# A change to a kernel

A Trainium2 kernel in Tile. Each change is traced through the code before it is run; then its result is given, and at the end why.

## The inputs

From the reference program:

~~~python
D_MODEL = 2048
BATCH = 1
SEQ = 256
DEPTH = 1
PLE_DIM = 256
BLK = 128
EPS = 1e-6
A_HEAD_DIM = 128
A_WIDTH = D_MODEL // 2
A_HEADS = A_WIDTH // A_HEAD_DIM
A_BRANCHES = ((128, 1), (512, 4), (2048, 16))
B_HEAD_DIM = 64
B_WIDTH = D_MODEL - A_WIDTH
B_HEADS = B_WIDTH // B_HEAD_DIM
B_GROUP = 8
B_KV_HEADS = B_HEADS // B_GROUP
B_WINDOW = 128
MIX_WIDTH = A_WIDTH + B_WIDTH
IN_COLS = 3 * A_WIDTH + B_WIDTH + 2 * B_KV_HEADS * B_HEAD_DIM
N_GROUPS = 4
EXPERTS_PER_GROUP = 8
N_EXPERTS = N_GROUPS * EXPERTS_PER_GROUP
TOP_K = 2
D_EXPERT = D_MODEL // 8
kernel_name = "hymba_dilated_sinkswa_hiermoe_ple"
_drawn_inputs = setup_inputs
def setup_inputs(seed: int = 0) -> dict:
    key = jax.random.key(seed)
    ks = jax.random.split(key, 20)
    def nrm(k, shape, scale):
        return jax.random.normal(k, shape, jnp.float32) * scale
    return {
        "x": nrm(ks[0], (BATCH, SEQ, D_MODEL), 1.0),
        "p": nrm(ks[1], (DEPTH, BATCH, SEQ, PLE_DIM), 1.0),
        "w_in": nrm(ks[2], (DEPTH, D_MODEL, IN_COLS), D_MODEL ** -0.5),
        "w_out": nrm(ks[3], (DEPTH, MIX_WIDTH, D_MODEL), MIX_WIDTH ** -0.5),
        "sinks": nrm(ks[4], (DEPTH, B_HEADS), 1.0),
        "g_mix": 1.0 + nrm(ks[5], (DEPTH, D_MODEL), 0.02),
        "g_moe": 1.0 + nrm(ks[6], (DEPTH, D_MODEL), 0.02),
        "g_ple": 1.0 + nrm(ks[7], (DEPTH, D_MODEL), 0.02),
        "g_final": 1.0 + nrm(ks[8], (D_MODEL,), 0.02),
        "w_grp": nrm(ks[9], (DEPTH, D_MODEL, N_GROUPS), D_MODEL ** -0.5),
        "b_grp": nrm(ks[10], (DEPTH, N_GROUPS), 0.01),
        "w_exp": nrm(ks[11], (DEPTH, D_MODEL, N_GROUPS, EXPERTS_PER_GROUP), D_MODEL ** -0.5),
        "b_exp": nrm(ks[12], (DEPTH, N_GROUPS, EXPERTS_PER_GROUP), 0.01),
        "w_gate": nrm(ks[13], (DEPTH, N_EXPERTS, D_MODEL, D_EXPERT), D_MODEL ** -0.5),
        "w_up": nrm(ks[14], (DEPTH, N_EXPERTS, D_MODEL, D_EXPERT), D_MODEL ** -0.5),
        "w_down": nrm(ks[15], (DEPTH, N_EXPERTS, D_EXPERT, D_MODEL), D_EXPERT ** -0.5),
        "w_ple": nrm(ks[16], (DEPTH, PLE_DIM, D_MODEL), PLE_DIM ** -0.5),
        "w_ple_gate": nrm(ks[17], (DEPTH, D_MODEL, D_MODEL), D_MODEL ** -0.5),
    }
def setup_inputs(seed=0):
    import zlib
    import numpy as np
    out = dict(_drawn_inputs(seed))
    spreads = {}
    factors = {'g_ple': 39.959, 'g_final': 8.194, 'b_grp': 5.384, 'b_exp': 4.703}
    for name, (base, spread) in spreads.items():
        noise = np.random.default_rng([zlib.crc32(name.encode()), seed]).standard_normal(out[name].shape)
        drawn = base * np.exp(spread * noise) if base else spread * noise
        out[name] = __import__('jax').numpy.asarray(drawn.astype(out[name].dtype))
    for name, factor in factors.items():
        out[name] = (out[name] * factor).astype(out[name].dtype)
    return out
~~~

## The kernel

This version passes the check below. Parts that the changes do not touch are left out, as marked.

~~~python
import math
import numpy as np
import concourse.bass as bass
import concourse.tile as tile
from concourse import bacc, bass_utils, mybir
from concourse._compat import with_exitstack
from concourse.masks import make_identity
F32 = mybir.dt.float32
F32R = mybir.dt.float32r
BF16 = mybir.dt.bfloat16
I32 = mybir.dt.int32
U32 = mybir.dt.uint32
AF = mybir.ActivationFunctionType
ALU = mybir.AluOpType
AX = mybir.AxisListType
PSUM = bass.MemoryType.PSUM
P = 128
S = 256
D = 2048
NT = 2
NC = D // P
IN_COLS = 4352
AH = 8
BH = 16
BP = BH // 2
NG = 4
EPG = 8
NE = NG * EPG
GW = 8
NL = GW + NE
DE = 256
CAP = 32
PLE = 256
EPS = 1e-6
BIG = 1.0e30
DELAYS = (0, 2, 4, 5, 6)
CUT = (0, 0, 0, 4, 6)
W4 = 4
ON_V = (6, 7)
CUT_G = ()
LOOK = 4
SECOND = (0, 1)
BLOCKS = ((0, 512), (512, 512), (1024, 512), (1536, 256), (1792, 256))
CHUNK = [b // P for b, _ in BLOCKS]
WARM = (1, 1)
START = (6, 8)
PACE = ((0,) + (2,) * 7, (0,) + (2,) * 7, (2, 4, 4, 4), (4, 3, 1, 0))
QA, KA, VA, QB, KB = 0, 1024, 2048, 3072, 4096
class Ring:
    def __init__(self, nc):
        self.nc, self.slots, self.turn = nc, [], 0
    def grow(self, pool, n):
        self.slots += [[self.turn + 0.5, pool] for _ in range(n)]
    def tile(self, shape, name, dtype=F32, keep=False):
        self.turn += 1
        slot = min(self.slots, key=lambda s: s[0])
        slot[0] = math.inf if keep else self.turn
        self.last = slot
        return slot[1].tile(shape, dtype, name=name, tag="w")
    def load(self, view, shape, name):
        w = self.tile(shape, name)
        self.nc.sync.dma_start(w, view)
        return w
@with_exitstack
def layer(ctx, tc, T, out):
    nc = tc.nc
    V, A, G, PE = nc.vector, nc.scalar, nc.gpsimd, nc.tensor
    x = T["x"][0]
    w_in = T["w_in"][0]
    w_out = T["w_out"][0]
    const = ctx.enter_context(tc.tile_pool(name="const", bufs=1))
    ident = const.tile([P, P], F32, name="ident")
    ones = const.tile([P, P], F32, name="ones")
    eps = const.tile([P, 1], F32, name="eps")
    iota0 = const.tile([P, NE], F32, name="iota0")
    iota1 = const.tile([P, NE], F32, name="iota1")
    ones_b = const.tile([P, P], BF16, name="ones_b")
    triu_b = const.tile([P, P], BF16, name="triu_b")
    gmoe = const.tile([P, NC], F32, name="gmoe")
    gmoe_r = const.tile([P, NC], F32, name="gmoe_r")
    wcomb = const.tile([P, NT, NE], F32, name="wcomb")
    rank = const.tile([P, NT, NE], F32, name="rank")
    rstd1 = const.tile([P, NT], F32, name="rstd1")
    cnt_i = const.tile([P, 1], I32, name="cnt_i")
    sel = const.tile([P, P], F32, name="sel")
    brt = const.tile([P, NL], F32, name="brt")
    ss4 = const.tile([P, NT, 4], F32, name="ss4")
    hpool = ctx.enter_context(tc.tile_pool(name="hpool", bufs=1))
    h = hpool.tile([P, NT, D], F32, name="h")
    h_flat = h.rearrange("p t d -> p (t d)")
    ring1 = ctx.enter_context(tc.tile_pool(name="ring1", bufs=3))
    ring = Ring(nc)
    ring.grow(ring1, 3)
    pool_mix = tc.tile_pool(name="mix", bufs=1, reuse_waits="tile")
    mix = pool_mix.__enter__()
    mix_hi = mix.tile([P, NC, S], F32R, name="mix_hi")
    mix_lo = mix.tile([P, NC, S], F32R, name="mix_lo")
    gmix = mix.tile([P, NC], F32, name="gmix")
    sink = mix.tile([P, BH], F32, name="sink")
    nsink = mix.tile([P, BH], F32, name="nsink")
    wr = mix.tile([P, NC * NL + 96 - NL], F32, name="wr")
    wr_v = wr[:, 0 : NC * NL].rearrange("p (b c n) -> p b c n", b=4, c=4)
    def rows4(v):
        return v.rearrange("(b p c) -> p b c", b=4, c=4)
    make_identity(nc, ident)
    G.memset(ones, 1.0)
    A.dma_start(gmix.rearrange("p (b c) -> p b c", b=4), rows4(T["g_mix"][0]))
    w_in_v = w_in.rearrange("(b p c) n -> p b c n", b=4, c=4)
    first = [ring.tile([P, 2, 4, 512], "w") for _ in range(2)]
    def load_x(b):
        cs = slice(b * 512, (b + 1) * 512)
        for t in range(NT):
            nc.sync.dma_start(h[:, t, cs], x[t * P : (t + 1) * P, cs])
    for b in range(4):
        load_x(b)
        nc.sync.dma_start(first[b // 2][:, b % 2], w_in_v[:, b, :, QB : QB + 512])
    G.dma_start(sink, T["sinks"].to_broadcast([P, BH]))
    G.dma_start(gmoe, T["g_moe"][0].rearrange("(p c) -> p c", c=NC))
    G.dma_start(gmoe_r.rearrange("p (b c) -> p b c", b=4), rows4(T["g_moe"][0]))
    G.dma_start(brt[:, 0:NG], T["b_grp"].to_broadcast([P, NG]))
    G.dma_start(brt[:, GW:NL], T["b_exp"].rearrange("o g e -> o (g e)").to_broadcast([P, NE]))
    V.memset(eps, EPS)
    V.memset(brt[:, NG:GW], -BIG)
    def router_setup():
        G.memset(wr[:, NC * NL :], 0.0)
        G.memset(wr_v[:, :, :, NG:GW], 0.0)
        for b in range(4):
            rows = slice(b * 512, (b + 1) * 512)
            nc.sync.dma_start(wr_v[:, b, :, 0:NG], T["w_grp"][0][rows].rearrange("(p c) g -> p c g", c=4))
            nc.sync.dma_start(wr_v[:, b, :, GW:NL], T["w_exp"][0][rows].rearrange("(p c) g e -> p c (g e)", c=4))
        triu = qkv.tile([P, P], F32, name="triu", tag="bias", bufs=4)
        G.memset(triu, 1.0)
        G.affine_select(triu, triu, [[1, P]], ALU.is_ge, 0.0, base=0, channel_multiplier=-1)
        G.iota(iota0, [[1, NE]], base=0, channel_multiplier=0, allow_small_or_imprecise_dtypes=True)
        G.iota(iota1, [[1, NE]], base=1, channel_multiplier=0, allow_small_or_imprecise_dtypes=True)
        G.memset(sel, 0.0)
        for j in range(4):
            G.affine_select(sel[:, 0:32], sel[:, 0:32], [[1, 32]], ALU.not_equal, 1.0, base=32 * j, channel_multiplier=-1)
        V.tensor_copy(ones_b, ones)
        V.tensor_copy(triu_b, triu)
        wv = wr_v.rearrange("p b c n -> p (b c) n")
        V.tensor_tensor(wv, wv, gmoe_r.unsqueeze(2).to_broadcast([P, NC, NL]), ALU.mult)
    pool_split = tc.tile_pool(name="split", bufs=4, reuse_waits="tile")
    split = pool_split.__enter__()
    pool_qkv = tc.tile_pool(name="qkv", bufs=1, reuse_waits="tile")
    qkv = pool_qkv.__enter__()
    pool_xn = tc.tile_pool(name="xn", bufs=1, side="right", reuse_waits="tile")
    xn = pool_xn.__enter__()
    xn_hi = xn.tile([P, NC, S], F32R, name="xn_hi")
    xn_lo = xn.tile([P, NC, S], F32R, name="xn_lo")
    pool_mm = tc.tile_pool(name="ps_mm", bufs=2, space=PSUM, reuse_waits="tile")
    ps_mm = pool_mm.__enter__()
    pool_at = tc.tile_pool(name="ps_at", bufs=1, space=PSUM, reuse_waits="tile")
    ps_at = pool_at.__enter__()
    dist = qkv.tile([P, 2 * P], F32, name="dist")
    nlc_a = qkv.tile([P, 2 * P], F32, name="nlc_a")
    nlc_b = qkv.tile([P, 2 * P], F32, name="nlc_b")
    def distance_tables():
        di = qkv.tile([P, 2 * P], I32, name="di", tag="bias", bufs=4)
        m4 = qkv.tile([P, 2 * P], I32, name="m4", tag="bias", bufs=4)
        cc = qkv.tile([P, 2 * P], F32, name="cc", tag="bias", bufs=4)
        tmp = qkv.tile([P, 2 * P], F32, name="tmp", tag="bias", bufs=4)
        G.iota(dist, [[-1, 2 * P]], base=P, channel_multiplier=1, allow_small_or_imprecise_dtypes=True)
        G.iota(di, [[-1, 2 * P]], base=P, channel_multiplier=1)
        G.memset(nlc_b, 0.0)
        G.affine_select(nlc_b, nlc_b, [[-1, 2 * P]], ALU.is_ge, BIG, base=P, channel_multiplier=1)
        G.affine_select(nlc_b, nlc_b, [[1, 2 * P]], ALU.is_ge, BIG, base=-1, channel_multiplier=-1)
        V.tensor_scalar(cc, dist, float(P), None, ALU.is_le)
# ... lines 169 to 178 left out
    ssq = mix.tile([P, NT, 4], F32, name="ssq")
    rstd0 = mix.tile([P, NT], F32, name="rstd0")
    rb = qkv.tile([P, S], F32, name="rb")
    def x_block(b):
        h_v = h[:, :, b * 512 : (b + 1) * 512].rearrange("p t (q c) -> p t c q", c=4)
        for c in range(0, 4, 2):
            tp = ps_at.tile([P, 2, S], F32, name="tp", tag="S", bufs=2)
# ... lines 186 to 196 left out
    def x_squares(b):
        for t in range(NT):
            jk = qkv.tile([P, 512], F32, name="jk", tag="tt", bufs=2)
            hb = h[:, t, b * 512 : (b + 1) * 512]
            if t:
                V.tensor_tensor_reduce(jk, hb, hb, 1.0, 0.0, ALU.mult, ALU.add, ssq[:, t, b : b + 1])
            else:
                A.activation(jk, hb, AF.Square, accum_out=ssq[:, t, b : b + 1])
    def input_factor():
        V.tensor_reduce(rstd0, ssq, AX.X, ALU.add)
        A.activation(rstd0, rstd0, AF.Sqrt, bias=eps, scale=1.0 / D)
        V.reciprocal(rstd0, rstd0)
    def input_factor_rows():
        tp = ps_at.tile([P, 2, S], F32, name="tp", tag="S", bufs=2)
        for t in range(NT):
            rc = qkv.tile([P, P], F32, name="rc", tag="bias", bufs=4)
            V.tensor_scalar(rc, ones, rstd0[:, t : t + 1], None, ALU.mult)
            PE.matmul(tp[:, 0, t * P : (t + 1) * P], rc, ident, start=(t == 0), stop=True, skip_group_check=True)
        V.tensor_copy(rb, tp[:, 0, :])
    def split_w(wv, n):
        wh = split.tile([P, 512], F32R, name="wh", tag="wh")
        wl = split.tile([P, 512], F32R, name="wl", tag="wl")
        A.activation(wh[:, :n], wv, AF.Copy)
        V.tensor_tensor(wl[:, :n], wv, wh[:, :n].bitcast(F32), ALU.subtract)
        return wh, wl
    def chunk(ps, c, whl, n, token_major):
        wh, wl = whl
        if token_major:
            for t in range(NT):
# ... lines 226 to 230 left out
                PE.matmul(o, xl, wh[:, :n], start=False, stop=(c == NC - 1), skip_group_check=True)
        else:
            for f in range(n // P):
                o = ps[:, f * S : (f + 1) * S]
                fh = wh[:, f * P : (f + 1) * P]
                fl = wl[:, f * P : (f + 1) * P]
                PE.matmul(o, fh, xn_hi[:, c, :], start=(c == 0 and f % 2 == 0), stop=False, skip_group_check=True)
                PE.matmul(o, fh, xn_lo[:, c, :], start=False, stop=False, skip_group_check=True)
                PE.matmul(o, fl, xn_hi[:, c, :], start=False, stop=(c == NC - 1), skip_group_check=True)
    def load_columns(col, n, b0, nb):
        w = ring.tile([P, nb, 4, n], "w")
        for b in range(nb):
            nc.sync.dma_start(w[:, b], w_in_v[:, b0 + b, :, col : col + n])
        return w
    def projection(col, n, token_major, w=None, ahead=()):
        ps = ps_mm.tile([P, 1024], F32, name="ps", tag="mm")
        nb = 2 if n == 512 else 4
        ahead = list(ahead)
        for b0 in range(0, 4, nb):
            w = w if w is not None and b0 == 0 else load_columns(col, n, b0, nb)
            for k in range(4 * nb):
                whl = ahead.pop(0) if ahead else split_w(w[:, k // 4, k % 4, :], n)
                chunk(ps, 4 * b0 + k, whl, n, token_major)
        return ps
    def scaled(dst, ps, scale):
        n = dst.shape[1]
        V.scalar_tensor_tensor(
            dst, ps, scale, rb.unsqueeze(1).to_broadcast([P, n, S]), ALU.mult, ALU.mult
        )
    kpad = qkv.tile([P, 2, 2, S], F32, name="kpad")
    vb = qkv.tile([P, NT, P], F32, name="vb")
    qb = qkv.tile([P, BP, S], F32, name="qb")
    with tc.manual_schedule():
        ps = ps_mm.tile([P, 1024], F32, name="ps", tag="mm")
        def cut(n):
            return split_w(first[n // 8][:, n // 4 % 2, n % 4, :], 512)
        idle = ps_at.tile([P, 512], F32, name="idle", tag="O")
# ... lines 268 to 274 left out
        for n in range(NC):
            chunk(ps, n, ahead.pop(0), 512, False)
            if n + 3 < NC:
                ahead.append(cut(n + 3))
            else:
                ahead.append(split_w(kv_w[:, 0, n + 3 - NC, :], 256))
            if n in (0, 4, 8):
# ... lines 282 to 293 left out
    vbt = qkv.tile([P, S], F32, name="vbt")
    V.tensor_tensor(vbt, ps[:, S : 2 * S], rb, ALU.mult)
    tp = ps_at.tile([P, 2, S], F32, name="tp", tag="S", bufs=2)
    for t in range(NT):
        PE.transpose(tp[:, 0, t * P : (t + 1) * P], vbt[:, t * P : (t + 1) * P], ident)
    A.copy(vb.rearrange("p t d -> p (t d)"), tp[:, 0, :])
    V.tensor_scalar(nsink, sink, -1.0, None, ALU.mult)
    distance_tables()
    def head_bias(slope, nlc):
        nb = qkv.tile([P, 2 * P], F32, name="nb", tag="bias", bufs=4)
        G.tensor_scalar(nb, dist, slope, None, ALU.mult)
        G.tensor_tensor(nb, nb, nlc, ALU.add)
        return nb
    def normalise(pr, den, n):
        rec = qkv.tile([P, 4], F32, name="rec", tag="rec", bufs=3)
        V.reciprocal(rec[:, : 2 * n], den[:, : 2 * n])
        for i in range(n):
            V.tensor_scalar(pr[:, i, 0:P], pr[:, i, 0:P], rec[:, 2 * i : 2 * i + 1], None, ALU.mult)
            V.tensor_scalar(pr[:, i, P:384], pr[:, i, P:384], rec[:, 2 * i + 1 : 2 * i + 2], None, ALU.mult)
    def masked_exp(tt, pr, i, s0, s1, nb, first, nm, den):
        V.tensor_tensor_reduce(tt[:, i, 0:P], s0, nb[:, P : 2 * P], 1.0, first, ALU.add, ALU.min, nm[:, 2 * i : 2 * i + 1])
        V.tensor_tensor_reduce(tt[:, i, P:384], s1, nb, 1.0, first, ALU.add, ALU.min, nm[:, 2 * i + 1 : 2 * i + 2])
        A.activation(pr[:, i, 0:P], tt[:, i, 0:P], AF.Exp, bias=nm[:, 2 * i : 2 * i + 1], scale=-1.0, accum_out=den[:, 2 * i : 2 * i + 1])
        A.activation(pr[:, i, P:384], tt[:, i, P:384], AF.Exp, bias=nm[:, 2 * i + 1 : 2 * i + 2], scale=-1.0, accum_out=den[:, 2 * i + 1 : 2 * i + 2])
    def probs_t(pr, i):
        tp = ps_at.tile([P, 512], F32, name="tpp", tag="T")
        for b in range(3):
            PE.transpose(tp[:, b * P : (b + 1) * P], pr[:, i, b * P : (b + 1) * P], ident)
        pt = qkv.tile([P, 384], F32, name="pt", tag="pt", bufs=3)
        A.copy(pt, tp[:, 0:384])
        return pt
    def put_mixed(kc, o):
        A.activation(mix_hi[:, kc, :], o, AF.Copy)
        V.tensor_tensor(mix_lo[:, kc, :], o, mix_hi[:, kc, :].bitcast(F32), ALU.subtract)
    def head_a(hd, q, k, v, i):
        s = ps_at.tile([P, 512], F32, name="s", tag="S", bufs=2)
# ... lines 330 to 332 left out
        tt = qkv.tile([P, 2, 384], F32, name="tt", tag="tt", bufs=2)
        nm = qkv.tile([P, 4], F32, name="nm", tag="nm", bufs=3)
        den = qkv.tile([P, 4], F32, name="den", tag="den", bufs=3)
# ... lines 336 to 338 left out
        o = ps_at.tile([P, 512], F32, name="o", tag="O")
# ... lines 340 to 342 left out
    def pair_b(j):
        kv = j // 4
        s0 = ps_at.tile([P, 512], F32, name="s0", tag="S", bufs=2)
        s1 = ps_at.tile([P, 512], F32, name="s1", tag="S", bufs=2)
        PE.matmul(s0[:, 0:S].rearrange("p (i k) -> p i k", i=2), qb[:, j, 0:P], kpad[:, kv, :, 0:P], start=True, stop=True)
        PE.matmul(s1, qb[:, j, P:S], kpad[:, kv].rearrange("p i k -> p (i k)"), start=True, stop=True)
        tt = qkv.tile([P, 2, 384], F32, name="tt", tag="tt", bufs=2)
        nm = qkv.tile([P, 4], F32, name="nm", tag="nm", bufs=3)
        den = qkv.tile([P, 4], F32, name="den", tag="den", bufs=3)
        es = qkv.tile([P, 4], F32, name="es", tag="es", bufs=3)
# ... lines 353 to 363 left out
        o = ps_at.tile([P, 512], F32, name="o", tag="O")
# ... lines 365 to 370 left out
    def proj_fm(col, dst, scale):
        scaled(dst, projection(col, 512, False).rearrange("p (f s) -> p f s", f=4), scale)
    proj_fm(QB + 512, qb[:, 4:8, :], -(64.0 ** -0.5))
    for half in range(2):
        qa = qkv.tile([P, 4, S], F32, name="qa", tag="qa", bufs=2)
        ka = qkv.tile([P, 4, S], F32, name="ka", tag="ka", bufs=2)
        va = qkv.tile([P, NT, 512], F32, name="va", tag="va", bufs=1)
        pairs = iter(range(BP) if half == 0 else ())
        for _, j in zip(range(3), pairs):
            pair_b(j)
# ... lines 381 to 395 left out
    ring.grow(ctx.enter_context(tc.tile_pool(name="ring2", bufs=2, side="right", reuse_waits="tile")), 2)
    pool_qkv.__exit__(None, None, None)
    ring.grow(ctx.enter_context(tc.tile_pool(name="ring3", bufs=3, side="right", reuse_waits="tile")), 3)
    lg = ps_at.tile([P, 512], F32, name="lg", tag="O")
    work = tc.tile_pool(name="work", bufs=1, reuse_waits="tile")
    wk = work.__enter__()
    w_out_v = w_out.rearrange("(k p) n -> p k n", p=P)
    for cb in range(4):
        ps = ps_mm.tile([P, 1024], F32, name="ps", tag="mm")
# ... lines 405 to 416 left out
        for t in range(NT):
# ... lines 418 to 420 left out
            tp = ps_at.tile([P, 4, P], F32, name="tp", tag="S", bufs=2)
            for c in range(4):
                PE.transpose(tp[:, c, :], hb_v[:, c, :], ident)
            jk = ps_at.tile([P, 512], F32, name="jk", tag="T")
            if t:
                V.tensor_tensor_reduce(jk, hb, hb, 1.0, 0.0, ALU.mult, ALU.add, ss4[:, t, cb : cb + 1])
            else:
                A.activation(jk, hb, AF.Square, accum_out=ss4[:, t, cb : cb + 1])
            ht = wk.tile([P, 4, P], F32, name="ht", tag="ht", bufs=3)
            A.copy(ht, tp)
            for c in range(4):
                PE.matmul(
                    lg[:, t * 96 : (t + 1) * 96], ht[:, c, :], wr[:, (4 * cb + c) * NL : (4 * cb + c) * NL + 96],
                    start=(cb == 0 and c == 0 and t == 0), stop=(cb == 3 and c == 3), skip_group_check=True,
                )
        if cb == 2:
# ... lines 437 to 440 left out
    ha = ctx.enter_context(tc.tile_pool(name="hacc", bufs=1, reuse_waits="tile"))
    hid_all = ha.tile([P, NE, 2, CAP], F32, name="hid_all")
    acc = [ha.tile([P, NT, 512], F32, name="acc0")]
    ring.grow(ctx.enter_context(tc.tile_pool(name="ring4", bufs=2, reuse_waits="tile")), 2)
    pool_exs = tc.tile_pool(name="exs", bufs=1, reuse_waits="tile")
    exs = pool_exs.__enter__()
    pool_ex = tc.tile_pool(name="ex", bufs=1, reuse_waits="tile")
    exq = pool_ex.__enter__()
    ss = const.tile([P, NT], F32, name="ss")
    V.tensor_reduce(ss, ss4, AX.X, ALU.add)
    A.activation(rstd1, ss, AF.Sqrt, bias=eps, scale=1.0 / D)
    V.reciprocal(rstd1, rstd1)
    spare = hid_all[:, 8:16].rearrange("p e c r -> p (e c r)")
    L = spare[:, 0 : NT * NL].rearrange("p (t n) -> p t n", t=NT)
# ... lines 455 to 458 left out
    gix = const.tile([P, NT, 8], U32, name="gix")
    eix = const.tile([P, NT, 8], U32, name="eix")
    ohg = const.tile([P, NT, NG], F32, name="ohg")
    M = const.tile([P, NT, NE], BF16, name="M")
# ... lines 463 to 467 left out
    psk = ctx.enter_context(tc.tile_pool(name="ps_ks", bufs=1, space=PSUM, reuse_waits="tile"))
    pool_pe = tc.tile_pool(name="ps_ex", bufs=2, space=PSUM, reuse_waits="tile")
    pse = pool_pe.__enter__()
    def busy(v, n):
        idle = psk.tile([P, 512], F32, name="idle", tag="tp")
        for _ in range(n):
            PE.matmul(idle[0:32, :], v, h[:, 0, 0:512], start=True, stop=True)
# ... lines 475 to 496 left out
    cu = psk.tile([P, 512], F32, name="cu", tag="dn")
# ... lines 498 to 500 left out
    pg = const.tile([P, NT], F32, name="pg")
    ngm = const.tile([P, NT], F32, name="ngm")
    w1 = const.tile([P, NT], F32, name="w1")
    w2 = const.tile([P, NT], F32, name="w2")
    ex = const.tile([P, NT], F32, name="ex")
    cmax = const.tile([P, 1], F32, name="cmax")
# ... lines 507 to 531 left out
    def spread(v, t, g):
        return v[:, t, 4 * g : 4 * g + 4].unsqueeze(2).to_broadcast([P, 4, CAP])
    def take(steps, n):
        for _ in zip(range(n), steps):
            pass
    agenda = []
    clock = [0]
    def gather(g, xg):
        gr = exq.tile([P, NT, P], F32, name="gr", tag="gr")
        for t in range(NT):
            V.tensor_tensor(gr[:, t, :].rearrange("p (e r) -> p e r", e=4), spread(rank, t, g), io4, ALU.is_equal)
            V.tensor_scalar(gr[:, t, :], gr[:, t, :], rstd1[:, t : t + 1], None, ALU.mult)
        for c in range(0, NC, 4):
            px = pse.tile([P, 4, P], F32, name="px", tag="px")
            for k in range(4):
                for t in range(NT):
                    PE.matmul(px[:, k, :], h_v[:, t, c + k, :], gr[:, t, :], start=(k == 0 and t == 0), stop=(t == 1), skip_group_check=True)
            V.tensor_tensor(xg[:, c : c + 4, :], px, gmoe[:, c : c + 4].unsqueeze(2).to_broadcast([P, 4, P]), ALU.mult)
            yield
    def gather_first(xg):
        gr = exs.tile([P, NT, CAP], F32, name="gr0", tag="pw")
        rows = acc[0][:, 1, :]
        ps = pse.tile([P, 512], F32, name="px0", tag="px")
        tp = pse.tile([P, 4, P], F32, name="px1", tag="px")
# ... lines 556 to 563 left out
        ps_v, rows_v = (v.rearrange("p (q c) -> p c q", c=4) for v in (ps, rows))
        A.copy(rows_v[:, 0:2, :], ps_v[:, 0:2, :])
        V.tensor_copy(rows_v[:, 2:4, :], ps_v[:, 2:4, :])
        for c in range(4):
# ... lines 568 to 575 left out
    def load_expert(e):
        ws = []
        for name, v in (("wg", w_gate[e]), ("wu", w_up[e])):
            w = ring.tile([P, NC, DE], name)
            if e:
                nc.sync.dma_start(w, v.rearrange("(p c) f -> p c f", c=NC))
            else:
                nc.sync.dma_start(w.rearrange("p (b c) f -> p b c f", b=4), v.rearrange("(b p c) f -> p b c f", b=4, c=4))
            ws.append(w)
        return ws
    def hidden(e, xg):
        q = e % 4
        ws = load_expert(e)
        gu = pse.tile([P, 2, DE], F32, name="gu", tag="gu")
        gs = exq.tile([P, 2, DE], F32, name="gs", tag="gs")
        gt = psk.tile([P, 4, P], F32, name="gt", tag="tp")
        for k, i in [(k, i) for k in range(2) for i in range(4)]:
            for j in range(4):
                c = 4 * i + j if e else 4 * j + i
                PE.matmul(
                    gu[32 * j : 32 * j + 32, k, :], xg[:, c, 32 * q : 32 * q + 32] if e else xg[:, i, j, :], ws[k][:, c, :],
                    start=(i == 0 and k == 0), stop=(i == 3), skip_group_check=True,
                )
            if i == 3:
                if k:
                    V.tensor_copy(gs[:, k, :], gu[:, k, :])
                else:
                    A.copy(gs[:, k, :], gu[:, k, :])
            yield
        for k in range(2):
            for c in range(2):
                PE.matmul(
                    gt[:, 2 * k + c, :], gs[:, k, :].rearrange("p (q c) -> p c q", c=2)[:, c, :], sel,
                    start=(k == 0 and c == 0), stop=True, skip_group_check=True,
                )
        hid = hid_all[:, e]
        A.activation(hid, gt[:, 0:2, 0:CAP], AF.Silu)
        V.tensor_tensor(hid, gt[:, 2:4, 0:CAP], hid, ALU.mult)
    def load_down(g, b):
        w = ring.tile([P, 2, 4, 512], "wd")
        for c in range(2):
            nc.sync.dma_start(
                w[:, c], w_down[4 * g : 4 * g + 4].rearrange("e (p c) d -> c p e d", c=2)[c, :, :, 512 * b : 512 * b + 512]
            )
        return w
    def place_weights(g, gw):
        for t in range(NT):
            gv = gw[:, t, :].rearrange("p (e r) -> p e r", e=4)
            V.tensor_tensor(gv, spread(rank, t, g), io4, ALU.is_equal)
            V.tensor_tensor(gv, gv, spread(wcomb, t, g), ALU.mult)
        return gw
    def places(g, pw):
        gw = place_weights(g, exs.tile([P, NT, P], F32, name="gw", tag="gw"))
        tp = psk.tile([P, 512], F32, name="tpw", tag="tp")
        for t in range(NT):
            PE.transpose(tp[:, t * P : (t + 1) * P], gw[:, t, :], ident)
        A.copy(pw, tp[:, 0:S])
    def products(dn, g, wd):
        for c in range(2):
            for q in range(4):
                PE.matmul(
                    dn[32 * q : 32 * q + 32, :], hid_all[:, 4 * g + q, c, :], wd[:, c, q, :],
                    start=(c == 0), stop=(c == 1),
                )
    def down(g, wd, y):
        dn = psk.tile([P, 512], F32, name="dn", tag="dn")
        products(dn, g, wd)
        A.copy(y, dn)
    def spread_rows(g, b, y, pw):
        for t in range(NT):
            sc = psk.tile([P, 512], F32, name="sc", tag="sc", bufs=2)
            PE.matmul(sc, pw[:, t * P : (t + 1) * P], y, start=True, stop=True)
            a = acc[b][:, t, :]
            V.tensor_tensor(a, h[:, t, 0:512] if g == 0 and b == 0 else a, sc, ALU.add)
    def overflow():
        wov = hid_all[:, NE - 1].rearrange("p t e -> p t e")
        V.tensor_scalar(wov, rank, float(CAP), None, ALU.is_gt)
        V.tensor_tensor(wov, wov, wcomb, ALU.mult)
        for t in range(NT):
            mt = exq.tile([P, NC, P], F32, name="mt", tag="xg")
            for c in range(NC):
                px = pse.tile([P, P], F32, name="pxm", tag="px")
                sc = exs.tile([P, P], F32, name="scm", tag="gw")
# ... lines 659 to 661 left out
            with tc.For_i(0, NE, 1) as i:
                we = w1[:, 0:1]
                V.tensor_copy(we, wov[:, t, bass.ds(i, 1)])
                gu = pse.tile([P, 2, DE], F32, name="guf", tag="gu")
                for c in range(0, NC, 2):
                    for k, src in enumerate((w_gate, w_up)):
                        w = exs.tile([P, 2, DE], F32, name="wf", tag="y")
# ... lines 669 to 671 left out
                hf = exq.tile([P, DE], F32, name="hf", tag="gr")
# ... lines 673 to 675 left out
                tp = psk.tile([P, 512], F32, name="tpf", tag="tp")
                for c in range(2):
                    PE.transpose(tp[:, c * P : (c + 1) * P], hf.rearrange("p (q c) -> p c q", c=2)[:, c, :], ident)
                hft = exs.tile([P, 2, P], F32, name="hft", tag="gw")
                V.tensor_copy(hft.rearrange("p c t -> p (c t)"), tp[:, 0:S])
                for j in range(8):
                    wd = exs.tile([P, 2, DE], F32, name="wdf", tag="y")
                    nc.sync.dma_start(wd, w_down[bass.ds(i, 1)].rearrange("o (p c) d -> p (o c) d", c=2)[:, :, DE * j : DE * j + DE])
                    sc = psk.tile([P, 512], F32, name="scf", tag="sc", bufs=2)
                    for c in range(2):
                        PE.matmul(sc[:, 0:DE], hft[:, c, :], wd[:, c, :], start=(c == 0), stop=(c == 1))
                    hb = acc[j // 2][:, t, DE * (j % 2) : DE * (j % 2) + DE]
                    V.tensor_tensor(hb, hb, sc[:, 0:DE], ALU.add)
    def embedding():
        pin = late[:, D : 2 * D - 512].rearrange("p (t d) -> p t d", t=NT)[:, :, 0:PLE]
        pt = late[:, 2 * D - 512 :].rearrange("p (c t) -> p c t", c=2)
        wple = ring.tile([P, 2, D], "wple", keep=True)
        slot = ring.last
        nc.sync.dma_start(pin, T["p"][0, 0].rearrange("(t q) d -> q t d", q=P))
        nc.sync.dma_start(wple, T["w_ple"][0].rearrange("(q c) n -> q c n", c=2))
        pin_v = pin.rearrange("p t (q c) -> p t c q", c=2)
        px = psk.tile([P, 2, S], F32, name="pxp", tag="sc", bufs=2)
        for c in range(2):
            for t in range(NT):
                PE.transpose(px[:, c, t * P : (t + 1) * P], pin_v[:, t, c, :], ident)
        A.copy(pt, px)
        for n in range(8):
            t, j = n % 2, n // 2
            sc = psk.tile([P, 512], F32, name="scp", tag="sc", bufs=2)
            for c in range(2):
                PE.matmul(sc, pt[:, c, t * P : (t + 1) * P], wple[:, c, 512 * j : 512 * j + 512], start=(c == 0), stop=(c == 1))
            A.copy(emb[:, j // 2, t, 512 * (j % 2) : 512 * (j % 2) + 512], sc)
            if n == 7:
                slot[0] = ring.turn
            yield
    def load_gain():
        for (base, n), first in zip(BLOCKS, CHUNK):
            c = n // P
            G.dma_start(gple[:, first : first + c], T["g_ple"][0][base : base + n].rearrange("(p c) -> p c", c=c))
    for g in range(n_groups):
        if g == n_groups - 1:
            rest = ring.tile([P, 4, NT, 512], "acc", keep=True)
# ... lines 718 to 723 left out
        xg = exq.tile([P, NC, P], F32, name="xg", tag="xg")
# ... lines 725 to 730 left out
        if g == 2:
            late = ring.tile([P, 2 * D], "late", keep=True)
            emb = ring.tile([P, 2, NT, 1024], "emb", keep=True)
            blocks = embedding()
            load_gain()
        for q in range(4):
            if g or q:
                take(hidden(4 * g + q, xg), 9)
            if g in (2, 3):
                next(blocks)
        wd = load_down(g, 0)
        if g == 0:
            weights()
        pw = exs.tile([P, S], F32, name="pw", tag="pw")
        places(g, pw)
        y = exs.tile([P, 512], F32, name="y", tag="y")
        down(g, wd, y)
        spread_rows(g, 0, y, pw)
    pool_pe.__exit__(None, None, None)
    pool_ex.__exit__(None, None, None)
    pool_exs.__exit__(None, None, None)
    fin = ctx.enter_context(tc.tile_pool(name="fin", bufs=1, reuse_waits="tile"))
    split = ctx.enter_context(tc.tile_pool(name="split2", bufs=3, reuse_waits="tile"))
    psf = ctx.enter_context(tc.tile_pool(name="ps_fin", bufs=2, space=PSUM, reuse_waits="tile"))
    n_hi = ring.tile([P, NC, S], "n_hi", F32R, True)
    n_lo = ring.tile([P, NC, S], "n_lo", F32R, True)
    gfin = late[:, 0:D]
    z = h
    ss4 = fin.tile([P, NT, 4], F32, name="ss4f")
    ss5 = fin.tile([P, NT, len(BLOCKS)], F32, name="ss5")
    rstd2 = fin.tile([P, NT], F32, name="rstd2")
    def block(b):
        base, n = BLOCKS[b]
        return acc[base // 512][:, :, base % 512 : base % 512 + n]
    def operand(b):
        chunks = BLOCKS[b][1] // P
        a_v = block(b).rearrange("p t (q c) -> p t c q", c=chunks)
        for c in range(0, chunks, 2):
            tp = psk.tile([P, 2, S], F32, name="tpn", tag=("tp", "sc")[c // 2], bufs=1 + c // 2)
# ... lines 770 to 781 left out
    def squares(b):
        for t in range(NT):
            jk = split.tile([P, 512], F32, name="jk", tag="wl")
            A.activation(jk[:, : BLOCKS[b][1]], block(b)[:, t, :], AF.Square, accum_out=ss5[:, t, b : b + 1])
    def load_gate(b, part):
        base, n = BLOCKS[b]
        chunks = n // P
        width = 4096 // chunks
        rows = T["w_ple_gate"][0][base : base + n].rearrange("(q c) n -> q c n", c=chunks)
        w = ring.tile([P, chunks, width], "wpg", F32, True)
        slot = ring.last
        if b == len(BLOCKS) - 1:
            for cb in range(4):
                nc.sync.dma_start(w[:, :, cols(cb)], rows[:, :, cols(cb)])
            return w, slot
        for c in range(0, chunks, chunks // 2):
            cs = slice(c, c + chunks // 2)
            nc.sync.dma_start(w[:, cs], rows[:, cs, part * width : (part + 1) * width])
        return w, slot
    def gate_part(o, t, n, whl, start, stop):
        nh = n_hi[:, n, t * P : (t + 1) * P]
        nl = n_lo[:, n, t * P : (t + 1) * P]
        PE.matmul(o, nh, whl[0], start=start, stop=False, skip_group_check=True)
        PE.matmul(o, nh, whl[1], start=False, stop=False, skip_group_check=True)
        PE.matmul(o, nl, whl[0], start=False, stop=stop, skip_group_check=True)
    def cols(cb):
        return slice(cb * 512, (cb + 1) * 512)
    def cuts():
        for b in range(len(BLOCKS) - 1):
            chunks = BLOCKS[b][1] // P
            for part in range(chunks // 2):
                w, slot = load_gate(b, part)
                for n in range(8):
                    i, k = n // chunks, n % chunks
                    if b == len(BLOCKS) - 2:
                        i = (i + 2) % 4
                    whl = split_w(w[:, k, 512 * i : 512 * i + 512], 512)
# ... lines 819 to 821 left out
    def last_cuts(w):
        w_hi = ring.tile([P, 8, 512], "w_hi", F32R, True)
        w_lo = ring.tile([P, 8, 512], "w_lo", F32R, True)
        for n in range(8):
            wv = w[:, n % 2, 512 * (n // 2) : 512 * (n // 2) + 512]
            A.activation(w_hi[:, n, :], wv, AF.Copy)
            (G if n in CUT_G else V).tensor_tensor(w_lo[:, n, :], wv, w_hi[:, n, :].bitcast(F32), ALU.subtract)
            yield w_hi[:, n, :], w_lo[:, n, :]
    class Ahead:
        def __init__(self, pieces, n):
            self.pieces, self.n, self.ready = pieces, n, []
        def look(self, n):
            while len(self.ready) < n:
                p = next(self.pieces, None)
                if p is None:
                    break
                self.ready.append(p)
        def next(self):
            self.look(self.n + 1)
            return self.ready.pop(0)
    def gate(pieces):
        for b in range(len(BLOCKS) - 1):
            chunks = BLOCKS[b][1] // P
            for cb in range(4) if b < len(BLOCKS) - 2 else (2, 3, 0, 1):
                ps = psf.tile([P, 1024], F32, name="ps", tag="mm")
                for k in range(chunks):
                    whl = pieces.next()
                    for t in range(NT):
                        gate_part(ps[:, t * 512 : (t + 1) * 512], t, CHUNK[b] + k, whl, k == 0, k == chunks - 1)
                    if k == chunks - 1:
                        zb = z[:, :, cols(cb)]
                        pv = ps.rearrange("p (t n) -> p t n", t=NT)
                        if b:
                            if b == len(BLOCKS) - 2 and cb < 2:
                                held_ps[cb] = pv
                                zb = (pv, zb)
                            else:
                                zb = (zb, zb)
                            V.tensor_tensor(zb[0], pv, zb[1], ALU.add)
                        else:
                            A.copy(zb, pv)
                    yield
    def at(delay, f):
        agenda.append((clock[0] + delay, len(agenda), f))
    def tick(n):
        clock[0] += n
        for due in sorted(a for a in agenda if 0 <= a[0] <= clock[0]):
            due[2]()
            agenda[due[1]] = (-1, due[1], None)
    def factor(dst, ss, n):
        V.tensor_reduce(dst, ss, AX.X, ALU.add)
        V.tensor_scalar(dst, dst, 1.0 / D, EPS, ALU.mult, ALU.add)
        G.tensor_tensor(dst, dst, mhalf, ALU.pow)
    def finish(t, cb, ps):
        i = 4 * t + cb
        sg = late[:, D + 512 * (i % 4) : D + 512 * (i % 4) + 512]
        eb = emb[:, cb // 2, t, 512 * (cb % 2) : 512 * (cb % 2) + 512]
        a = acc[cb][:, t, :]
        E = V if i in ON_V else G
        d = DELAYS
        at(d[0], lambda: A.activation(sg, ps, AF.Sigmoid, scale=rstd2[:, t : t + 1]))
        at(d[1 if E is V else 0], lambda: E.tensor_tensor(sg, sg, eb, ALU.mult))
        at(d[2], lambda: V.tensor_tensor(a, a, sg, ALU.add))
        at(d[3], lambda: A.activation(sg, a, AF.Square, accum_out=ss4[:, t, cb : cb + 1]))
        if cb == 3:
            at(d[4], lambda: finish_rows(t))
    def finish_rows(t):
        r = fin.tile([P, 1], F32, name="r", tag="r", bufs=2)
        factor(r, ss4[:, t, :], 1)
        for cb in range(4):
            o = z[:, t, cols(cb)]
            V.scalar_tensor_tensor(o, acc[cb][:, t, :], r, gfin[:, cols(cb)], ALU.mult, ALU.mult)
            nc.sync.dma_start(out[t * P : (t + 1) * P, cols(cb)], o)
    def last_operand(t, tp):
        a_v = block(4)[:, t, :].rearrange("p (q c) -> p c q", c=2)
        for k in range(2):
            PE.transpose(tp[:, t, k, :], a_v[:, k, :], ident)
        ts = slice(t * P, (t + 1) * P)
        for k in range(2):
            n = CHUNK[4] + k
            A.activation(n_hi[:, n, ts], tp[:, t, k, :], AF.Copy, scale=gple[:, n : n + 1])
        for k in range(2):
            n = CHUNK[4] + k
            V.scalar_tensor_tensor(
                n_lo[:, n, ts], tp[:, t, k, :], gple[:, n : n + 1], n_hi[:, n, ts].bitcast(F32), ALU.mult, ALU.subtract
            )
        jk = split.tile([P, 512], F32, name="jk", tag="wl")
        A.activation(jk[:, : BLOCKS[4][1]], block(4)[:, t, :], AF.Square, accum_out=ss5[:, t, 4:5])
        factor(rstd2[:, t : t + 1], ss5[:, t, :], 1)
    def bank(t, cb, tag):
        ps = psk.tile([P, 512], F32, name="ps", tag=tag, bufs=2 if tag == "sc" else 1)
        PE.matmul(ps, n_hi[0:1, 0, 0:P], n_hi[0:1, 0:2, :].rearrange("p c t -> p (c t)"), start=True, stop=True)
        A.copy(ps, z[:, t, cols(cb)])
        return ps
    nc.sync.dma_start(late[0:1, D:], T["g_final"].unsqueeze(0))
    for j in range(4):
        tp = psk.tile([P, 512], F32, name="tpg", tag="sc", bufs=2)
        PE.matmul(tp, ones[0:1, :], late[0:1, D + 512 * j : D + 512 * j + 512], start=True, stop=True)
        A.copy(gfin[:, 512 * j : 512 * j + 512], tp)
    A.activation(rstd2[:, 0:1], eps, AF.Sigmoid)
    wrow = brt[:, NC : NC + n_groups]
    mhalf = brt[:, NC + n_groups : NC + n_groups + 1]
    G.memset(mhalf, -0.5)
    held_ps = {}
    held = [v[:, 12:16, :][:, g % 4, :] for v in (n_hi, n_lo) for g in range(4)]
    pw_all = {g: late[:, D + 256 * i : D + 256 * i + 256] for i, g in enumerate((0, 1, 4, 5))}
    y_all = late[:, D + 1024 : D + 1536]
    def whole(gs, b):
        return b == len(BLOCKS) - 1 and gs[0] in pw_all
    y_hi = fin.tile([P, 512], F32R, name="y_hi")
    y_lo = fin.tile([P, 512], F32R, name="y_lo")
    def weigh(g):
        gw = place_weights(g, late[:, D + 1536 : D + 1792].rearrange("p (t q) -> p t q", t=NT))
        yield
        tp = psk.tile([P, 512], F32, name="tpw", tag="sc", bufs=2)
        for t in range(NT):
            PE.transpose(tp[:, t * P : (t + 1) * P], gw[:, t, :], ident)
        V.tensor_reduce(wrow[:, g : g + 1], tp[:, 0:S], AX.X, ALU.add)
        V.tensor_scalar(held[g], tp[:, 0:S], 0.0, None, ALU.is_gt)
        if g in pw_all:
            A.copy(pw_all[g], tp[:, 0:S])
        yield
    def load_rows(gs, b):
        base, n = BLOCKS[b]
        w = ring.tile([P, 2, 4 * len(gs), n], "wd")
        for c in range(2):
            nc.sync.dma_start(
                w[:, c],
                w_down[4 * gs[0] : 4 * gs[-1] + 4].rearrange("e (p c) d -> c p e d", c=2)[c, :, :, base : base + n],
            )
        return w
    def down_rows(gs, b, wd, tag):
        n = BLOCKS[b][1]
        dn = psk.tile([P, 512], F32, name="dn", tag=tag)
        parts = [slice(n * j, n * j + n) for j in range(len(gs))]
        for j, g in enumerate(gs):
            products(dn[:, parts[j]], g, wd[:, :, 4 * j : 4 * j + 4, :])
        if whole(gs, b):
            A.copy(y_all, dn)
            return
        for part, g in zip(parts, gs):
            w = wrow[:, g : g + 1]
            A.activation(y_hi[:, part], dn[:, part], AF.Copy, scale=w)
            V.scalar_tensor_tensor(y_lo[:, part], dn[:, part], w, y_hi[:, part].bitcast(F32), ALU.mult, ALU.subtract)
    def add_rows(gs, b, final=False):
        n = BLOCKS[b][1]
        ab = block(b)
        for t in range(0, NT, 512 // n):
            sc = psk.tile([P, 512], F32, name="sc", tag="sc", bufs=2)
            ts = range(t, t + 512 // n)
            for i, u in enumerate(ts):
                o = sc[:, n * i : n * i + n]
                terms = [
                    (rows, y, n * j)
                    for j, g in enumerate(gs)
                    for rows, y in (((pw_all[g], y_all),) if whole(gs, b) else ((held[g], y_hi), (held[g], y_lo)))
                ]
                for j, (rows, y, lo) in enumerate(terms):
                    PE.matmul(
                        o, rows[:, u * P : (u + 1) * P], y[:, lo : lo + n],
                        start=(j == 0), stop=(j == len(terms) - 1), skip_group_check=True,
                    )
            if final:
                for i in range(NT):
                    V.tensor_tensor(ab[:, i, :], ab[:, i, :], sc[:, n * i : n * i + n], ALU.add)
                return
            a = ab[:, t : t + 512 // n, :]
            V.tensor_tensor(a, a, sc.rearrange("p (t n) -> p t n", n=n), ALU.add)
    take(weigh(0), 2)
    with tc.manual_schedule():
        pieces = Ahead(cuts(), 2)
        steps = gate(pieces)
        for b in range(1, len(BLOCKS)):
            op = operand(b - 1)
            if b < 3:
                units = [(g,) for g in range(n_groups)]
            else:
                units = [(g, g + 1) for g in ((0, 2, 4, 6) if b == 3 else (2, 6, 0, 4))]
            for u, gs in enumerate(units):
                if b == 4 and u == W4:
                    last = Ahead(last_cuts(load_gate(4, 0)[0]), 0)
                wd = load_rows(gs, b)
                if b == 4 and u == 3 and W4 == 4:
                    last = Ahead(last_cuts(load_gate(4, 0)[0]), 0)
                if b == 1 and u < 7:
                    nxt = weigh(u + 1)
                    take(nxt, 1)
                if b == 4 and u == 3:
                    take(steps, 99)
                    bank_a = bank(0, 2, "dn")
                    bank_b = bank(0, 3, "sc")
                    last.look(CUT[3])
                down_rows(gs, b, wd, ("dn", "tp")[u % 2])
                if u == 0:
                    for _ in range(2):
                        take(op, 1)
                        take(steps, b > 1)
                take(steps, PACE[b - 1][u])
                if u == 1:
                    squares(b - 1)
                if b == 4 and W4 <= u < 3:
                    last.look(CUT[u])
                if b == 1 and u < 7:
                    take(nxt, 1)
                add_rows(gs, b, b == 4 and u == 3)
        last.look(CUT[4])
        tp = psk.tile([P, NT, 2, P], F32, name="tpn", tag="tp")
        last_operand(0, tp)
        banks = {(0, 2): bank_a, (0, 3): bank_b}
        for t in range(NT):
            for cb in range(4):
                if t == 0:
                    last.look(min(8, 2 * cb + LOOK))
                if (t, cb) == SECOND:
                    last_operand(1, tp)
                if (t, cb) == (0, 3):
                    banks[1, 2] = bank(1, 2, "sc")
                if (t, cb) == (1, 1):
                    banks[1, 3] = bank(1, 3, "dn")
                ps = held_ps[cb][:, t, :] if cb < 2 else banks[t, cb]
                for k in range(2):
                    gate_part(ps, t, 14 + k, last.ready[2 * cb + k], False, k == 1)
                    tick(1)
                finish(t, cb, ps)
        tick(99)
NAMES = (
    "x", "p", "w_in", "w_out", "sinks", "g_mix", "g_moe", "g_ple", "g_final", "w_grp", "b_grp",
    "w_exp", "b_exp", "w_gate", "w_up", "w_down", "w_ple", "w_ple_gate",
)
def kernel(**inputs):
    arrays = {f"in_{n}_dram": np.ascontiguousarray(inputs[n]) for n in NAMES}
    nc = bacc.Bacc("TRN2", target_bir_lowering=False, num_devices=1)
    T = {
        n: nc.dram_tensor(f"in_{n}_dram", arrays[f"in_{n}_dram"].shape, F32, kind="ExternalInput").ap()
        for n in NAMES
    }
    out = nc.dram_tensor("out_0_dram", (1, S, D), F32, kind="ExternalOutput").ap()
    with tile.TileContext(nc) as tc:
        layer(tc, T, out[0])
    r = bass_utils.run_bass_kernel_spmd(nc, [arrays], core_ids=[0])
    return r.results[0]["out_0_dram"]
~~~

## The check

Each version is built for the chip and then run in the instruction-level simulator with its race detector on. The run must end, and the outputs must be finite and agree with the reference within bounds. A version can fail by a data race, a semaphore race, a deadlock, NaN or inf, wrong values, a read of memory that it has not written, or a refusal by the build. The simulator fills memory that was never written with NaN and refuses most reads of bytes that still belong to an earlier tile. Tile gives a tile its slot at its first write; tiles of one tag take their slots in the order in which the code first writes them, while other ready work may be reordered; a deadlock over slots is found when the kernel is built. The race detector takes semaphore waits and drains, with what follows from them, as order. Queue order serves between TensorE's matmuls and transposes, except in the row-tile case below; on another engine it does not order a compute instruction's write after an earlier compute instruction's read, whatever the distance. It also counts as data races, when nothing orders them, two engines on one PSUM bank and 32-partition quadrant, reads included; two matmuls from different row tiles of one tiling mode into one bank and quadrant; and two Pool instructions in which different Q7 cores both read or both write the same 16 partitions, the cores being counted from each operand's start partition. A wait on an engine's compute instruction covers its earlier compute instructions. Most reads of SBUF or PSUM bytes last written under another tensor's name are refused, padding included.

## Change 1, to the kernel above

~~~diff
--- before.py
+++ after.py
@@ -34,8 +34,9 @@
 EPS = 1e-6
 BIG = 1.0e30
 DELAYS = (0, 2, 4, 5, 6)
-CUT = (0, 0, 0, 4, 6)
-W4 = 4
+CUT = (2, 6)
+UNITS = (((0, 1), (2, 3), (4, 5), (6, 7)), ((2, 3), (6, 7), (0, 1), (4,), (5,)))
+W4 = 5
 ON_V = (6, 7)
 CUT_G = ()
 LOOK = 4
@@ -44,7 +45,7 @@
 CHUNK = [b // P for b, _ in BLOCKS]
 WARM = (1, 1)
 START = (6, 8)
-PACE = ((0,) + (2,) * 7, (0,) + (2,) * 7, (2, 4, 4, 4), (4, 3, 1, 0))
+PACE = ((0,) + (2,) * 7, (0,) + (2,) * 7, (2, 4, 4, 4), (4, 3, 1, 0, 0))
 QA, KA, VA, QB, KB = 0, 1024, 2048, 3072, 4096
 class Ring:
     def __init__(self, nc):
@@ -957,7 +958,7 @@
         for j, g in enumerate(gs):
             products(dn[:, parts[j]], g, wd[:, :, 4 * j : 4 * j + 4, :])
         if whole(gs, b):
-            A.copy(y_all, dn)
+            A.copy(y_all[:, : n * len(gs)], dn[:, : n * len(gs)])
             return
         for part, g in zip(parts, gs):
             w = wrow[:, g : g + 1]
@@ -996,22 +997,23 @@
             if b < 3:
                 units = [(g,) for g in range(n_groups)]
             else:
-                units = [(g, g + 1) for g in ((0, 2, 4, 6) if b == 3 else (2, 6, 0, 4))]
+                units = UNITS[b - 3]
             for u, gs in enumerate(units):
                 if b == 4 and u == W4:
                     last = Ahead(last_cuts(load_gate(4, 0)[0]), 0)
+                final = b == 4 and u == len(units) - 1
                 wd = load_rows(gs, b)
-                if b == 4 and u == 3 and W4 == 4:
+                if final and W4 == len(units):
                     last = Ahead(last_cuts(load_gate(4, 0)[0]), 0)
                 if b == 1 and u < 7:
                     nxt = weigh(u + 1)
                     take(nxt, 1)
-                if b == 4 and u == 3:
+                if final:
                     take(steps, 99)
                     bank_a = bank(0, 2, "dn")
                     bank_b = bank(0, 3, "sc")
-                    last.look(CUT[3])
-                down_rows(gs, b, wd, ("dn", "tp")[u % 2])
+                    last.look(CUT[0])
+                down_rows(gs, b, wd, ("tp", "dn")[(len(units) - 1 - u) % 2])
                 if u == 0:
                     for _ in range(2):
                         take(op, 1)
@@ -1019,12 +1021,10 @@
                 take(steps, PACE[b - 1][u])
                 if u == 1:
                     squares(b - 1)
-                if b == 4 and W4 <= u < 3:
-                    last.look(CUT[u])
                 if b == 1 and u < 7:
                     take(nxt, 1)
-                add_rows(gs, b, b == 4 and u == 3)
-        last.look(CUT[4])
+                add_rows(gs, b, final)
+        last.look(CUT[1])
         tp = psk.tile([P, NT, 2, P], F32, name="tpn", tag="tp")
         last_operand(0, tp)
         banks = {(0, 2): bank_a, (0, 3): bank_b}
~~~

### Trace

1. The hunks in order.
- `CUT` shrinks to `(2, 6)`; `UNITS` is new; `W4 = 5`. They touch the lookahead into `w_hi`/`w_lo` and the group order of blocks 3 and 4.
- `PACE[3]` gains a fifth entry, 0. It touches the steps of `gate`.
- `down_rows` copies `dn[:, : n * len(gs)]` into the same columns of `y_all`.
- `units = UNITS[b - 3]`: block 3 keeps its four pairs; block 4 gets (2,3), (6,7), (0,1), (4,), (5,).
- `final` replaces `u == 3`; the PSUM tag becomes `("tp", "dn")[(len(units) - 1 - u) % 2]`.
- The mid-loop `last.look(CUT[u])` goes, and the other looks use `CUT[0]` and `CUT[1]`.

2. Constants and indices. The printed uses of `CUT` are `CUT[0]` and `CUT[1]`, both in range. `PACE[3]` has 5 entries for u = 0..4. With W4 = 5, `u == W4` never holds, while `final and W4 == len(units)` holds at u = 4, so `last` is made exactly once, before `last.look(CUT[0])`. The indices close.

3. Is the gate complete before its banks are used? `gate` has 16 + 16 + 16 + 8 = 56 steps. Block 1 takes 14, block 2 takes 2 + 14 = 16, block 3 takes 2 + 14 = 16, so 46 are done. Block 4 takes 2 + 4 at u=0, 3 at u=1, 1 at u=2: 56. At u=4, `take(steps, 99)` only exhausts the generator. `held_ps[0]` and `held_ps[1]` are set by steps 53 and 55, and z columns 2 and 3 by steps 49 and 51, before `bank(0, 2, "dn")` reads z. Closed.

4. Tags. For 8 or 4 units, u=0 gives index 1, "dn", and the last gives "tp", the same as `("dn", "tp")[u % 2]`. Block 4 now runs tp, dn, tp, dn, tp. Block 3 ended on tp, so u=0 of block 4 reuses that bank directly; the earlier dn was read out by `A.activation` and `V.scalar_tensor_tensor` inside its own `down_rows`. Then `operand(3)` has two chunks, so one `tpn` with tag "tp": it is created by `take(op, 1)`, after `down_rows` for u=0 has issued both readers of its bank. No reader stands later in the code than the write that needs the slot. It costs waiting, not a cycle.

5. The last unit. u=3 uses "dn", emptied by `A.copy(y_all[:, : ...], ...)`. At u=4 `bank_a` takes "dn" and holds it; `down_rows` uses "tp", a different bank. Had the old formula stayed, u=4 would have wanted "dn" while `bank_a` is live until the tail; the new index avoids that. After u=4's copy, `tp` of the tail takes "tp". `bank_b` holds one "sc", the final `sc` uses the other and is read by the V adds before `bank(1, 2, "sc")`. A released slot is then available; the extra `sc` of u=3 is also read by V before `bank_b`. Closed.

6. Ring slots. Ten slots are grown; `rest`, `late`, `emb`, `n_hi`, `n_lo` keep five. The release inside `cuts` is left out, so the worst case is that the block-3 gate slot is never released. Then block 4 has four slots: wd0, wd1, wd2, wd3 fill them, wd4 takes wd0's, the last gate weights wd1's, `w_hi` wd2's, `w_lo` wd3's. Every one of those `wd` tiles is last read in the `products` of units 0..3, all earlier in the code than u=4's `load_rows`, `load_gate` and first `look`. With the release there is one more slot, also last read by step 53 at u=1. No deadlock either way. wd for (4,) is 2·4·256·4 = 8192 bytes, below the 16384 of others in that tag, so space does not grow.

7. Single-group indexing. For gs=(4,), `load_rows` reads `w_down[16:20]`, four experts, into `w[:, c]` of [P, 4, 256]. `parts` is one slice 0:256; `products` takes `wd[:, :, 0:4, :]`. Each quadrant q gets start at c=0 and stop at c=1. Only columns 0..255 of `dn` are written, and only those are copied: the old whole-bank copy would have read unwritten columns. gs=(5,) reads experts 20..23 likewise.

8. `add_rows` for (4,): `range(0, 2, 2)` gives t=0, ts = 0, 1. `terms` is `(pw_all[4], y_all, 0)`, reading `y_all[:, 0:256]`, just written. Both halves of `sc` are written, with one start-and-stop matmul each; the second start clears bits only, as the Trainium skill's PSUM page states, and nothing accumulates further. The V add reads both halves. For (5,) `final` adds each half to `ab[:, i, :]`. All legal: V and A with one PSUM input, fp32.

9. Does u=4 overwrite `y_all` before u=3's matmuls read it? The A copy is a later write to the same `late` tile; the read/write dependency tracking of Tile orders ACT after those PE reads. The same tracking orders `finish`, whose `sg` reuses `late[:, D + 512 * (i % 4) ...]`, after the matmuls on `pw_all[4]`, `pw_all[5]` and `y_all`. Closed.

10. Held rows. `operand(3)` overwrites chunks 12 and 13 of `n_hi`/`n_lo`, which are `held[0]`, `held[1]`, `held[4]`, `held[5]`. In block 4 the units (0,1), (4,), (5,) satisfy `whole`, since 0, 4 and 5 are keys of `pw_all`, so they never read these. (2,3) and (6,7) read chunks 14 and 15, written over only by `last_operand` after the loop. Is a group missed or doubled? 2,3,6,7,0,1,4,5: each once.

11. Cuts. `look(2)` then `look(6)` fill `ready` without popping; the tail looks to 8 by cb=2. Index 2·cb + k needs 2, 4, 6, 8 entries and finds 6, 6, 8, 8. `w_hi`/`w_lo` chunks are written before being read. Closed. The rest of `operand` and `cuts` is left out, and is not altered here.

12. Weighing. The riskiest new access is the fifth `down_rows` beside the live `bank_a`; `("tp", "dn")[(len(units) - 1 - u) % 2]` puts it on "tp". Next is the half-width `y_all`, closed by the sliced copy. No fault remains, so the forecast is that it passes.

Verdict before the run: it passes the check (chance of passing: 92 in 100).

### Result

The version passed the check.

## Why change 1 passed

A near version deadlocked:

~~~text
DeadlockException: Deadlock detected!
Tile dn_7968 (needed by I-7969, InstMatmult from kernel.py::637) is waiting for a slot of tag 'dn' (without tag= or offset=, a tile's tag is its name) of pool 'ps_ks' (bufs=1); all of that tag's slots are held by ps_7956.
If the tiles on a line above must be live at the same time, raise bufs= for their tag or give some of them another tag.
  line 1059, in kernel: with tile.TileContext(nc) as tc:
~~~

From that version to this one:

~~~diff
--- before.py
+++ after.py
@@ -1014,5 +1014,5 @@
                     bank_b = bank(0, 3, "sc")
                     last.look(CUT[0])
-                down_rows(gs, b, wd, ("dn", "tp")[u % 2])
+                down_rows(gs, b, wd, ("tp", "dn")[(len(units) - 1 - u) % 2])
                 if u == 0:
                     for _ in range(2):
~~~

The easiest place to break is the fifth unit of block 4. When `final` holds, `bank_a = bank(0, 2, "dn")` runs before `down_rows`, and the "dn" tag has one buffer. The tail uses `bank_a` only after the unit loop, through `banks[t, cb]` in `gate_part` and `finish`, so no reader that could free its slot stands before the last `down_rows`.

With five units, u=4 gives `("dn", "tp")[u % 2]` the value "dn". The near version keeps that expression, and its build stopped there: `dn_7968` waits for tag 'dn' of 'ps_ks' (bufs=1), held by `ps_7956`. `bank` names its tile "ps"; that `ps_7956` is `bank_a` is likely, since the message does not name the variable. The deciding rule, one live tile per one-buffer tag, comes from the message.

`("tp", "dn")[(len(units) - 1 - u) % 2]` counts from the end, so the last unit always takes "tp". For eight or four units it gives the old order. In the passing kernel four units protected it: u=3 already fell on "tp".

The single-group units (4,) and (5,) fill only 256 columns of `dn`, and the copy is cut to `n * len(gs)`, so no unwritten column is read. The version without that cut was not run.

On a chip. No chip run of this version is shown, and a pass in the simulator leaves that open.

The trace in hindsight. The forecast was right, by the right cause: step 5 decided it, naming the old formula's clash with live `bank_a`.

Step 3 is false in "set by steps 53 and 55" and "at steps 49 and 51": each `cb` of gate block 3 takes two steps and acts on the second, so the numbers are 54 and 56, and 50 and 52. All still come before u=4.

Step 6 is false in "last read by step 53 at u=1": `Ahead(cuts(), 2)` cuts two pieces ahead, so piece 56 is cut at step 54, still u=1. Its slot account also rests on the left-out release in `cuts`; the pass settles that the build finds no slot deadlock there.

To carry over. When a change alters the number of trips of a loop that alternates one-buffer PSUM tags by index parity, work out the last trip's tag and compare it with any tile already held live past the loop.
